# A change to a kernel

A Trainium2 kernel in Tile for eight cores. Each change is traced through the code before it is run; then its result is given, and at the end why.

## The inputs

From the reference program:

~~~python
D_MODEL = 1024
BATCH = 1
SEQ = 256
DEPTH = 2
CHUNK = 64
HEAD_DIM = 64
EPS = 1e-6
ATTN_HEADS = 8
ATTN_WIDTH = ATTN_HEADS * HEAD_DIM
LEFT_CHUNKS = 8
BAND_CHUNKS = LEFT_CHUNKS + 1
BAND_LEN = BAND_CHUNKS * CHUNK
MAX_REL = 128
REL_TABLE = MAX_REL + CHUNK
SSM_WIDTH = D_MODEL // 4
SSM_GROUP = 16
SSM_GROUPS = SSM_WIDTH // SSM_GROUP
SSM_STATE = 64
DT_MIN = 1e-3
DT_MAX = 1e-1
RET_HEADS = 4
RET_WIDTH = RET_HEADS * HEAD_DIM
ROPE_BASE = 10000.0
MIX_WIDTH = ATTN_WIDTH + SSM_WIDTH + RET_WIDTH
IN_WIDTH = 3 * ATTN_WIDTH + SSM_WIDTH + 4 * RET_WIDTH
N_GROUPS = 4
EXPERTS_PER_GROUP = 8
N_EXPERTS = N_GROUPS * EXPERTS_PER_GROUP
TOP_K = 2
EXPERT_FF = 256
kernel_name = "hybrid_streaming_encoder_hmoe"
~~~

The reference program's inputs, by name, type and shape, before any split over the cores:

~~~text
x: bfloat16 [1, 256, 1024]
c: bfloat16 [1, 1024]
norm1_g: bfloat16 [2, 1024]
norm2_g: bfloat16 [2, 1024]
w_ada: bfloat16 [2, 1024, 6144]
b_ada: bfloat16 [2, 6144]
w_in: bfloat16 [2, 1024, 2816]
attn_rel_bias: bfloat16 [2, 8, 192]
ssm_a_re: bfloat16 [2, 16, 64]
ssm_a_im: bfloat16 [2, 16, 64]
ssm_log_dt: bfloat16 [2, 16]
ssm_b_re: bfloat16 [2, 16, 64, 16]
ssm_b_im: bfloat16 [2, 16, 64, 16]
ssm_c_re: bfloat16 [2, 16, 16, 64]
ssm_c_im: bfloat16 [2, 16, 16, 64]
ssm_d: bfloat16 [2, 256]
ssm_w_glu: bfloat16 [2, 256, 256]
ssm_b_glu: bfloat16 [2, 256]
ret_gn_g: bfloat16 [2, 256]
w_out: bfloat16 [2, 1024, 1024]
moe_w_group: bfloat16 [2, 1024, 4]
moe_b_group: bfloat16 [2, 4]
moe_w_expert: bfloat16 [2, 1024, 32]
moe_b_expert: bfloat16 [2, 32]
moe_w_gate: bfloat16 [2, 32, 1024, 256]
moe_w_up: bfloat16 [2, 32, 1024, 256]
moe_w_down: bfloat16 [2, 32, 256, 1024]
final_g: bfloat16 [1024]
~~~

## The kernel

This version passes the check below. Parts that the changes do not touch are left out, as marked.

~~~python
import math
import numpy as np
import ml_dtypes
import concourse.bass as bass
from concourse import mybir
BF = mybir.dt.bfloat16
F32 = mybir.dt.float32
I32 = mybir.dt.int32
E = mybir.EngineType
A = mybir.ActivationFunctionType
O = mybir.AluOpType
X = mybir.AxisListType.X
RG = [list(range(8))]
CORES = ("core_a", "core_b", "hbm")
EPS = 1e-6
# ... lines 16 to 21 stand in the diff
        "c": (None, CORES),
        "w_ada": (None, CORES, None),
# ... lines 24 to 37 left out
def _tables():
    bf = ml_dtypes.bfloat16
    ident = np.eye(128, dtype=np.float32)
# ... lines 41 to 58 left out
    trow = np.broadcast_to(np.arange(256, dtype=np.float32), (128, 256))
# ... lines 60 to 62 left out
    cst = np.concatenate([ident, ones, trow, perm, ct, st, anti, mask, tri, full, slot], 1).astype(bf)
# ... lines 64 to 75 left out
def kernel(tc, ins, outs):
# ... lines 77 to 84 left out
    V, S, G, PE, SP = nc.vector, nc.scalar, nc.gpsimd, nc.tensor, nc.sync
    sync = mybir.DependencyInfo(mybir.DependencyClass.Sync, mybir.DependencyReason.DATA)
    def tt(o, a, b, op, e=None):
        return (e or V).tensor_tensor(out=o, in0=a, in1=b, op=op)
    def ts(o, a, s1, op0, s2=None, op1=None, e=None):
        kw = {} if op1 is None else dict(op1=op1)
        return (e or V).tensor_scalar(out=o, in0=a, scalar1=s1, scalar2=s2, op0=op0, **kw)
    def stt(o, a, s, b, op0, op1):
        return V.scalar_tensor_tensor(out=o, in0=a, scalar=s, in1=b, op0=op0, op1=op1)
# ... lines 94 to 98 left out
    ):
        def ps(dt=F32, name="ps"):
            return pm.tile([128, 512 if dt == F32 else 1024], dt, name=name, tag="ps")
        modp = [kp.tile([128, 8, n], F32, name=f"modp{i}") for i, n in enumerate((16, 32, 48))]
# ... lines 103 to 107 left out
        cwk = [kp.tile([128, 2, 4], BF, name=f"cwk{l}") for l in range(2)]
        mrv = [[kp.tile([128, 8, 64], BF, name=f"mrv{l}{j}") for j in range(4)] for l in range(2)]
        hT1 = [[kp.tile([128, 4, 256], BF, name=f"hT1_{l}{j}") for j in range(2)] for l in range(2)]
        fin = [kp.tile([128, 2, 512], BF, name=f"fin{j}") for j in range(2)]
        shared = [t[:] for t in modp + yta + yts + ytr + sum(h2k, []) + msk + cwk + sum(mrv, []) + hT1[0] + hT1[1] + fin]
        with tc.collective(replica_groups=RG, shared_outs=shared, sems=len(shared)) as cc:
            nsem = [0]
            def xchg(dst, src, **kw):
                sem = cc.sems[nsem[0]]
                nsem[0] += 1
                inc = cc.remote_dma_broadcast_einops(dst, src, remote_sem=sem, **kw)
                cc.wait_inc(sem, inc, acquire=[dst])
            paced = []
            WINDOW = 3
            def pload(o, i):
                d = SP.dma_start(out=o, in_=i)
                if len(paced) >= WINDOW:
                    tc.add_manual_dep(d.ins, paced[-WINDOW].ins.name, sync, reason="pace")
                paced.append(d)
                return d
            wada = kp.tile([128, 6144], BF, name="wada", tag="wada")
# ... lines 129 to 133 left out
            cst = kp.tile([128, 2304], BF, name="cst")
# ... lines 135 to 141 left out
            rb = kp.tile([2, 192], BF, name="rb")
            bgl = kp.tile([1, 2, 256], BF, name="bgl")
            bglu = kp.tile([1, 2, 256], BF, name="bglu")
            epst = kp.tile([128, 1], F32, name="epst")
            G.memset(epst[:], EPS)
            nhalf = kp.tile([128, 2], F32, name="nhalf")
            G.memset(nhalf[:], -0.5)
            onesrow = kp.tile([1, 32], BF, name="onesrow")
# ... lines 150 to 155 left out
            are = kp.tile([128, 2], BF, name="are")
            aim = kp.tile([128, 2], BF, name="aim")
            ldt = kp.tile([128, 2], BF, name="ldt")
            G.dma_start(out=are[:], in_=ins["ssm_a_re"][:, :, :].rearrange("l g p -> (g p) l"))
            for g in range(2):
                G.dma_start(out=ldt[g * 64:(g + 1) * 64, :],
                            in_=bass.AP(ins["ssm_log_dt"][:, :].tensor, g, [[0, 64], [2, 2]]))
            G.dma_start(out=aim[:], in_=ins["ssm_a_im"][:, :, :].rearrange("l g p -> (g p) l"))
            ident, ones = cst[:, 0:128], cst[:, 128:256]
            trow, perm = cst[:, 256:512], cst[:, 512:640]
# ... lines 166 to 188 stand in the diff
            dd = kp.tile([32, 2], BF, name="dd")
            dec = kp.tile([128, 384], BF, name="dec")
            gng = kp.tile([128, 2, 32], BF, name="gng")
            gnh = kp.tile([128, 2, 32], F32, name="gnh")
            def setup_loads():
                for j, nm in enumerate(("re", "im")):
                    G.dma_start(out=br[:, :, j, :], in_=ins["ssm_b_" + nm][:, :, :, :].rearrange("l g p c -> (g p) l c"))
                for j, nm in enumerate(("re", "im")):
                    for g in range(2):
                        G.dma_start(out=cb[g * 16:(g + 1) * 16, :, j, g * 64:(g + 1) * 64],
                                    in_=ins["ssm_c_" + nm][:, g].rearrange("l c p -> c l p"))
                G.dma_start(out=dd[:], in_=ins["ssm_d"][:, :].rearrange("l p -> p l"))
                G.dma_start(out=gng[:], in_=bass.AP(ins["ret_gn_g"][:, :].tensor, 0, [[0, 128], [32, 2], [1, 32]]))
                G.tensor_scalar(out=bglu[:], in0=bgl[:], scalar1=0.5, scalar2=None, op0=O.mult)
                G.tensor_scalar(out=gnh[:], in0=gng[:], scalar1=0.5, scalar2=None, op0=O.mult)
            dmy = kp.tile([128, 4], F32, name="dmy")
            mod = kp.tile([128, 96], F32, name="mod")
            bada = kp.tile([128, 96], F32, name="bada")
            gvec = kp.tile([128, 40], F32, name="gvec")
# ... lines 208 to 210 left out
            def mod_send(i, w, c0, n):
                p = ps(name="pmod")
                for j in range(n):
# ... lines 214 to 221 stand in the diff
            def make_scale(l, which):
# ... lines 223 to 232 stand in the diff
                if pre is not None:
                    pre()
                for j in range(2):
                    S.activation(out=sq[:, 4 * j:4 * j + 4], in_=xT[:, 4 * j:4 * j + 4], func=A.Square)
# ... lines 237 to 243 stand in the diff
                xs = wk.tile([128, 8, 32], F32, name="nxs")
                for j in range(2):
                    q = slice(4 * j, 4 * j + 4)
# ... lines 247 to 270 stand in the diff
                    if l == 0:
                        mod_recv(0, 0, 16)
                    else:
                        mod_recv(2, 48, 48)
                    return make_scale(l, 0)
                h1b = [kp.tile([128, 4, 32], BF, name=f"h1b{l}{j}") for j in range(2)]
                last = norm(xT, ss, [t[:] for t in h1b], nwarm=(26 if l == 0 else 16), reload=reload)
# ... lines 278 to 304 stand in the diff
                G.tensor_copy(s3[:, 256:512], s2[:, 0:256])
                cosT.append(c2)
                ssA.append(s2)
                ssB.append(s3)
            def ssm_weights(l):
# ... lines 310 to 333 left out
            def attn_bias(l):
                p = ps()
                PE.matmul(p[:, 0:256], lhsT=anti, rhs=hk[:, l, 128:384], start=True, stop=True)
                PE.matmul(p[:, 256:512], lhsT=anti, rhs=hk[:, l, 0:256], start=True, stop=True)
                b = kp.tile([128, 512], BF, name=f"bias{l}")
                tt(b[:], p[:], mask, O.add)
                return b
            th = kp.tile([128, 1], F32, name="cth")
            S.activation(out=th[:], in_=ccol[:], func=A.Tanh, scale=0.5)
            cf = kp.tile([128, 1], F32, name="cf")
            ts(cf[:], ccol[:], 0.5, O.mult)
            stt(cond[:], th[:], 1.0, cf[:], O.add, O.mult)
# ... lines 346 to 393 stand in the diff
            t1_, t2_, t3_ = small("t1_"), small("t2_"), small("t3_")
            tt(wr[:], nr[:], lamr[:], O.mult)
            tt(t1_[:], ni[:], lami[:], O.mult)
            tt(t2_[:], ni[:], lamr[:], O.mult)
            tt(t3_[:], nr[:], lami[:], O.mult)
            tt(wr[:], wr[:], t1_[:], O.add)
# ... lines 400 to 403 left out
            ssmw, bias = [], []
# ... lines 405 to 416 left out
            def load_mid(l):
                wo = kp.tile([128, 8, 1024], BF, name="wo", tag="wo")
                wg = kp.tile([128, 2, 256], BF, name="wglu", tag="wglu")
                for h in range(4):
                    pload(wo[:, h, :], ins["w_out"][l, 0:512].rearrange("(q h) f -> q h f", h=4)[:, h, :])
                for h in range(2):
                    pload(wo[:, 6 + h, :], ins["w_out"][l, 768:1024].rearrange("(q h) f -> q h f", h=2)[:, h, :])
                pload(wg[:], ins["ssm_w_glu"][l].rearrange("(q h) f -> q h f", h=2))
# ... lines 425 to 431 stand in the diff
                    d_ = kp.tile([128, 2, 1024], BF, name="md", tag=f"md{e}")
# ... lines 433 to 439 stand in the diff
                    ws.append((gu, d_))
                return ws
            load_wada(0, 2048, 4096)
            mid = load_mid(0)
            load_router()
            moew = load_moe(0)
# ... lines 446 to 451 stand in the diff
                for k0 in (0, 4):
                    for p_, n, c in ((prq, 128, 128), (pu, 32, 416), (pqk, 128, 0)):
# ... lines 454 to 456 left out
                S.copy(out=rq[:], in_=prq[:, 0:256])
                u_ = wk.tile([32, 256], BF, name="u_")
                S.copy(out=u_[:], in_=pu[0:32, 0:256])
                psw = ps(name="psw")
                PE.matmul(psw[:, 0:256], lhsT=perm, rhs=rq[:], start=True, stop=True)
                q_ = wk.tile([64, 256], BF, name="q_")
                k_ = wk.tile([64, 256], BF, name="k_")
                S.activation(out=q_[:], in_=pqk[0:64, 0:256], func=A.Copy, scale=0.125)
# ... lines 465 to 472 stand in the diff
                    for i in range(2):
                        for k in range(8):
                            PE.matmul(ptm[:, i * 256:i * 256 + 160], lhsT=rhs(k)[:, i * 128:(i + 1) * 128],
                                      rhs=w[:, k, 256:416], start=(k == 0), stop=(k == 7))
# ... lines 477 to 482 stand in the diff
                PE.matmul(pb[:, 256:512], lhsT=bT[:, 128:256], rhs=u_[:], start=True, stop=True)
                qr = wk.tile([64, 256], BF, name="qr")
                kr = wk.tile([64, 256], BF, name="kr")
                tt(qr[:], r0[0:64, :], r1[0:64, :], O.add)
                tt(kr[:], r0[64:128, :], r1[64:128, :], O.add)
                if l == 0:
                    bias.append(attn_bias(0))
                b_ = wk.tile([128, 512], BF, name="b_", tag="b_")
# ... lines 491 to 501 left out
                z0 = wk.tile([128, 512], BF, name="z0", tag="z0")
                z1 = wk.tile([128, 512], BF, name="z1", tag="z1")
                z = wk.tile([128, 512], BF, name="z", tag="z")
                x0 = wk.tile([128, 512], BF, name="x0", tag="x0")
                x1 = wk.tile([128, 512], BF, name="x1", tag="x1")
                def scan(j):
                    c = slice(j * 256, (j + 1) * 256)
                    tt(z0[:, c], z0[:, c], z1[:, c], O.add)
                    V.tensor_tensor_scan(out=z[:, c], data0=rr[:, l:l + 1].to_broadcast([128, 256]),
# ... lines 511 to 528 stand in the diff
                PE.matmul(pyr[:, 0:64], lhsT=inn[:, 0:128], rhs=vv[:, 0, 64:128], start=True, stop=True)
# ... lines 530 to 553 stand in the diff
                py = ps(name="py")
                PE.matmul(py[0:32, 0:256], lhsT=dg[:], rhs=u_[:], start=True, stop=False)
                PE.matmul(py[0:32, 0:256], lhsT=cT[:, 2, :], rhs=x1[:, 0:256], start=False, stop=False)
                PE.matmul(py[0:32, 0:256], lhsT=cT[:, 0, :], rhs=x0[:, 0:256], start=False, stop=False)
                PE.matmul(py[0:32, 0:256], lhsT=cT[:, 2, :], rhs=x0[:, 256:512], start=False, stop=False)
                PE.matmul(py[0:32, 0:256], lhsT=cT[:, 1, :], rhs=x1[:, 256:512], start=False, stop=True)
# ... lines 560 to 576 left out
                stt(s1_[:], s0[:], 1.0, py[0:32, 0:256], O.add, O.mult)
                yrT = wk.tile([32, 256], BF, name="yrT")
                V.tensor_copy(yrT[:], pyt[0:32, 0:256])
                send(2, yrT)
                ya = wk.tile([64, 256], BF, name="ya")
                S.copy(out=ya[:], in_=pya[0:64, 0:256])
# ... lines 583 to 598 stand in the diff
                first = [True]
                def oproj(h, r_, last=False):
                    for m in range(8):
# ... lines 602 to 618 stand in the diff
                stt(ys2[:], sg[:].rearrange("p (a b) -> p a b", a=2), 1.0, ys[:], O.add, O.mult)
                S.activation(out=dmy[0:1, 0:1], in_=sg[0:1, 0:1], func=A.Sqrt, scale=0.0)
                for h in range(2):
# ... lines 622 to 646 stand in the diff
                gm = wk.tile([32, 8], F32, name="gm")
                V.reduce_max(out=gm[:, 0:1], in_=pr[0:32, 0:4], axis=X)
                mk = wk.tile([32, 4], F32, name="mk")
                ts(mk[:], pr[0:32, 0:4], gm[:, 0:1], O.is_ge, -1.0, O.add)
                em = wk.tile([32, 4, 8], F32, name="em")
                stt(em[:], mk[:].unsqueeze(2).to_broadcast([32, 4, 8]), 1e30,
                    pr[0:32, 4:36].rearrange("p (g e) -> p g e", g=4), O.mult, O.add)
                em2 = em[:].rearrange("p g e -> p (g e)")
                m8 = wk.tile([32, 8], F32, name="m8")
                V.max(out=m8[:], in_=em2)
# ... lines 657 to 667 stand in the diff
                mk8 = msk[l][:].rearrange("p h e -> p (h e)")
                pp = ps(name="pp")
# ... lines 670 to 675 left out
                oh = wk.tile([128, 2, 4, CAP], BF, name="oh")
# ... lines 677 to 696 stand in the diff
                        for k in range(2 * j, 2 * j + 2):
# ... lines 698 to 701 left out
                hc = [wk.tile([128, 2, 256], BF, name=f"hc{j}", tag=("b_", "z0", "z1", "z")[j]) for j in range(4)]
                for j in range(4):
                    o, i_ = hc[j][:].rearrange("p a b -> p (a b)"), pgt[j][:]
                    if j % 2 == 0:
# ... lines 706 to 716 stand in the diff
                        tt(woh[:, h], oh[:, h], cwk[l][:, h, :].unsqueeze(2).to_broadcast([128, 4, CAP]), O.mult, e=G)
                    pot = ps(BF, name="pot")
                    for a in range(2):
                        for h in range(2):
                            PE.transpose(pot[:, (a * 2 + h) * 128:(a * 2 + h + 1) * 128],
                                         woh[:, h, 2 * a:2 * a + 2, :].rearrange("p e c -> p (e c)"), ident)
                    for a in range(2):
                        S.copy(out=ohT[:, a, :].rearrange("p (s h q) -> p h s q", s=8, h=2),
                               in_=pot[:, a * 256:(a + 1) * 256].rearrange("p (h s q) -> p h s q", h=2, s=8))
                def gate_up(e):
                    gu = moew[e][0]
# ... lines 728 to 741 left out
                def down(a, pair, py2):
                    for n in range(2):
                        for ft in range(2):
                            for i in range(2):
                                PE.matmul(py2[n][i * CAP:(i + 1) * CAP, :], lhsT=pair[i][:, ft, :],
# ... lines 747 to 753 stand in the diff
                def scatter(y_, a, acc):
                    for m in range(8):
                        PE.matmul(acc[m // 2][:, (m % 2) * 256:(m % 2 + 1) * 256],
                                  lhsT=y_[m // 4][:, (m % 4) * 128:(m % 4 + 1) * 128], rhs=ohT[:, a, :],
                                  start=(a == 0 and m % 2 == 0), stop=(a == 1 and m % 2 == 1))
                hTf = kp.tile([128, 8, 2, 128], BF, name="hTf")
                def overflow(es, acc):
# ... lines 761 to 771 left out
                    for e in es:
                        gu, d_ = moew[e]
                        aT = wk.tile([128, 2, 8, 2, 16], BF, name="aT")
                        for h in range(2):
# ... lines 776 to 785 left out
                            for ft in range(2):
                                PE.transpose(pz[:, ft * 128:(ft + 1) * 128], o1[:, ft * 128:(ft + 1) * 128], ident)
                            V.tensor_copy(aT[:, :, :, h, :], pz[:, 0:256].rearrange("p (f s q) -> p f s q", f=2, s=8))
                        for ft in range(2):
                            for m in range(8):
                                PE.matmul(acc[m // 2][:, (m % 2) * 256:(m % 2 + 1) * 256],
                                          lhsT=d_[:, ft, m * 128:(m + 1) * 128],
# ... lines 793 to 802 stand in the diff
                acc = [ps(name=f"acc{j}") for j in range(4)]
                scatter(y0, 0, acc)
# ... lines 805 to 832 stand in the diff
                        for r in range(8):
                            PE.matmul(pz[:, i * 64:(i + 1) * 64], lhsT=ident, rhs=mrv[l][2 * j + i][:, r, :],
                                      start=(i == 0 and r == 0), stop=(i == 1 and r == 7))
# ... lines 836 to 844 stand in the diff
                    PE.transpose(p[0:32, k * 128:(k + 1) * 128], yb[:, 4 * j + k, :], ident)
                yo = kp.tile([32, 512], BF, name=f"yo{j}")
                if j == 0:
                    V.tensor_copy(yo[:], p[0:32, 0:512])
                else:
                    S.copy(out=yo[:], in_=p[0:32, 0:512])
                xchg(fin[j][:], yo[:], repeat="R (p h) f -> S (R p) h f", sizes=dict(p=16))
                SP.dma_start(out=out[0].rearrange("(q h) f -> q h f", h=2)[:, :, 512 * j:512 * j + 512], in_=fin[j][:])
~~~

## The check

Each version is built for the chip and then run in the instruction-level simulator with its race detector on. The run must end, and the outputs must be finite and agree with the reference within bounds. A version can fail by a data race, a semaphore race, a deadlock, NaN or inf, wrong values, a read of memory that it has not written, or a refusal by the build. The simulator fills memory that was never written with NaN and refuses most reads of bytes that still belong to an earlier tile. Tile gives a tile its slot at its first write; tiles of one tag take their slots in the order in which the code first writes them, while other ready work may be reordered; a deadlock over slots is found when the kernel is built. The race detector takes semaphore waits and drains, with what follows from them, as order. Queue order serves between TensorE's matmuls and transposes, except in the row-tile case below; on another engine it does not order a compute instruction's write after an earlier compute instruction's read, whatever the distance. It also counts as data races, when nothing orders them, two engines on one PSUM bank and 32-partition quadrant, reads included; two matmuls from different row tiles of one tiling mode into one bank and quadrant; and two Pool instructions in which different Q7 cores both read or both write the same 16 partitions, the cores being counted from each operand's start partition. A wait on an engine's compute instruction covers its earlier compute instructions. Most reads of SBUF or PSUM bytes last written under another tensor's name are refused, padding included.

## Change 1, to the kernel above

~~~diff
--- before.py
+++ after.py
@@ -16,6 +16,7 @@
 MAGIC = 12582912.0
 C1 = 6.28125
 C2 = 2.0 * math.pi - C1
+TWO_PI = 6.2831845
 CAP = 64
 def input_shard_spec():
     return {
@@ -166,23 +167,25 @@
             ct, st = cst[:, 640:896], cst[:, 896:1152]
             anti, mask = cst[:, 1152:1280], cst[:, 1280:1792]
             tri, full, slot = cst[:, 1792:1920], cst[:, 1920:2048], cst[:, 2048:2304]
-            def load_win(l, ld):
-                w = kp.tile([128, 8, 448], BF, name="win", tag="win")
+            win = [kp.tile([128, 8, 448], BF, name="win", tag="win")]
+            def load_win(l, ld, part=range(9)):
+                w = win[l]
                 src = ins["w_in"][l].rearrange("(k p) f -> p k f", p=128)
                 hp = pid // 2
                 own = hp * 64 + (pid % 2) * 32
                 oth = hp * 64 + (1 - pid % 2) * 32
-                for c0, n, off in (
+                cols = (
                     (128, 64, hp * 64 + 1792), (192, 64, hp * 64 + 2048), (416, 32, pid * 32 + 1536),
                     (0, 64, pid * 64), (64, 64, pid * 64 + 512),
                     (256, 64, pid * 64 + 1024), (320, 32, own + 2304), (352, 32, oth + 2304),
                     (384, 32, own + 2560),
-                ):
+                )
+                for i in part:
+                    c0, n, off = cols[i]
                     ld(w[:, :, c0:c0 + n], src[:, :, bass.ds(off, n)])
-                return w
-            win = load_win(0, lambda o, i: SP.dma_start(out=o, in_=i))
+            plain = lambda o, i: SP.dma_start(out=o, in_=i)
+            load_win(0, plain, range(3))
             SP.dma_start(out=rb[:], in_=ins["attn_rel_bias"][:, :, :].rearrange("l h n -> (l h) n"))
-            SP.dma_start(out=bgl[:], in_=ins["ssm_b_glu"][:, :].unsqueeze(0))
             rbx = kp.tile([2, 512], BF, name="rbx")
             hk = kp.tile([128, 2, 384], BF, name="hk")
             br = kp.tile([128, 2, 2, 16], BF, name="br")
@@ -214,8 +217,11 @@
                     PE.matmul(p[:, j:j + 1], lhsT=w[:, (c0 % 48 + j) * 128:(c0 % 48 + j + 1) * 128],
                               rhs=cond[:], start=True, stop=True)
                 m = kp.tile([128, n], F32, name=f"mods{i}")
-                V.tensor_copy(m[:], p[:, 0:n])
-                xchg(modp[i][:], m[:], repeat="R p f -> S p R f")
+                def go():
+                    last = V.tensor_copy(m[:], p[:, 0:n])
+                    xchg(modp[i][:], m[:], repeat="R p f -> S p R f")
+                    return last
+                return go
             def mod_recv(i, c0, n):
                 V.tensor_reduce(out=mod[:, c0:c0 + n], in_=modp[i][:].rearrange("p r j -> p j r"), axis=X, op=O.add)
                 tt(mod[:, c0:c0 + n], mod[:, c0:c0 + n], bada[:, c0:c0 + n], O.add)
@@ -223,10 +229,10 @@
                 sc = mod[:, l * 48 + which * 24 + 8: l * 48 + which * 24 + 16]
                 stt(scal[:, l * 2 + which, :], sc, 1.0, gvec[:, which * 16 + l * 8: which * 16 + l * 8 + 8], O.add, O.mult)
                 return scal[:, l * 2 + which, :], mod[:, l * 48 + which * 24: l * 48 + which * 24 + 8]
-            def warm(n, rhs):
+            def warm(n):
                 pw = ps(name="pw")
                 for i in range(n):
-                    PE.matmul(pw[:, 0:256], lhsT=ident, rhs=rhs, start=(i == 0), stop=(i == n - 1))
+                    PE.matmul(pw[:, 0:256], lhsT=ident, rhs=cst[:, 0:256], start=(i == 0), stop=(i == n - 1))
             def norm(xT, scale_shift, outs_bf, out_f=None, nwarm=0, pre=None, reload=A.Exp):
                 sq = wk.tile([128, 8, 32], BF, name="nsq")
                 p = ps(name="pn")
@@ -237,7 +243,7 @@
                     for k in range(4 * j, 4 * j + 4):
                         PE.matmul(p[:, 0:32], lhsT=ones, rhs=sq[:, k, :], start=(k == 0), stop=(k == 7))
                 if nwarm:
-                    warm(nwarm, sq[:].rearrange("p k t -> p (k t)"))
+                    warm(nwarm)
                 m = wk.tile([128, 32], F32, name="nms")
                 S.activation(out=m[:], in_=p[:, 0:32], func=A.Sqrt, bias=epst[:])
                 s, sh = scale_shift()
@@ -247,24 +253,28 @@
                     tt(xs[:, q], xT[:, q], s[:, q].unsqueeze(2).to_broadcast([128, 4, 32]), O.mult)
                 r = wk.tile([128, 32], F32, name="nrs")
                 V.reciprocal(out=r[:], in_=m[:])
-                S.activation(out=dmy[0:1, 1:2], in_=m[0:1, 0:1], func=reload, scale=0.0)
-                last = None
-                for j in range(2):
-                    q = slice(4 * j, 4 * j + 4)
-                    rb_ = r[:].unsqueeze(1).to_broadcast([128, 4, 32])
-                    if sh is None:
-                        tt(outs_bf[j], xs[:, q], rb_, O.mult)
-                        continue
-                    xr = wk.tile([128, 4, 32], F32, name=f"nxr{j}")
-                    shb = sh[:, q].unsqueeze(2).to_broadcast([128, 4, 32])
-                    tt(xr[:], xs[:, q], rb_, O.mult)
-                    if out_f is None:
-                        last = tt(outs_bf[j], xr[:], shb, O.add)
-                    else:
-                        hf = wk.tile([128, 4, 32], F32, name=f"nhf{j}")
-                        tt(hf[:], xr[:], shb, O.add)
-                        V.tensor_copy(outs_bf[j], hf[:])
-                        tt(out_f[:, q], hf[:], outs_bf[j], O.subtract, e=(G if j == 0 else V))
+                if reload is not None:
+                    S.activation(out=dmy[0:1, 1:2], in_=m[0:1, 0:1], func=reload, scale=0.0)
+                rb_ = r[:].unsqueeze(1).to_broadcast([128, 4, 32])
+                qs = [slice(4 * j, 4 * j + 4) for j in range(2)]
+                if sh is None:
+                    for j in range(2):
+                        tt(outs_bf[j], xs[:, qs[j]], rb_, O.mult)
+                    return None
+                xr = [wk.tile([128, 4, 32], F32, name=f"nxr{j}") for j in range(2)]
+                shb = [sh[:, q].unsqueeze(2).to_broadcast([128, 4, 32]) for q in qs]
+                for j in range(2):
+                    tt(xr[j][:], xs[:, qs[j]], rb_, O.mult)
+                if out_f is None:
+                    for j in range(2):
+                        last = tt(outs_bf[j], xr[j][:], shb[j], O.add)
+                    return last
+                for j in range(2):
+                    tt(xr[j][:], xr[j][:], shb[j], O.add)
+                for j in range(2):
+                    last = V.tensor_copy(outs_bf[j], xr[j][:])
+                for j in range(2):
+                    tt(out_f[:, qs[j]], xr[j][:], outs_bf[j], O.subtract, e=(G if j == 0 else V))
                 return last
             def send_h1(l, xT, reload=A.Exp):
                 def ss():
@@ -278,27 +288,30 @@
                 for j in range(2):
                     xchg(hT1[l][j][:], h1b[j][:], repeat="R p k t -> S p k (R t)")
                 return last
-            def sincos(outs_, phase, n):
-                for o, shift in outs_:
-                    f = wk.tile([128, 256], F32, name="scf", tag="scf", bufs=2)
-                    k_ = wk.tile([128, 256], F32, name="sck", tag="sck", bufs=2)
-                    if shift:
-                        ts(f[:, 0:n], phase, shift, O.add)
-                        src = f[:, 0:n]
-                    else:
-                        src = phase
-                    ts(k_[:, 0:n], src, MAGIC, O.add, MAGIC, O.subtract)
-                    tt(f[:, 0:n], src, k_[:, 0:n], O.subtract)
-                    ts(f[:, 0:n], f[:, 0:n], 0.4999999, O.min, -0.4999999, O.max)
-                    S.activation(out=o, in_=f[:, 0:n], func=A.Sin, scale=2 * math.pi)
             cosT, ssA, ssB = [], [], []
-            def ssm_tables(l):
-                ph = wk.tile([128, 256], F32, name="ph", tag="ph")
-                ts(ph[:], trow, fr[:, l:l + 1], O.mult)
+            def ssm_tables(l, extra=()):
                 c2 = kp.tile([128, 512], BF, name=f"cosT{l}")
                 s2 = kp.tile([128, 512], BF, name=f"sinA{l}")
                 s3 = kp.tile([128, 512], BF, name=f"sinB{l}")
-                sincos([(c2[:, 0:256], 0.25), (s2[:, 0:256], 0.0)], ph[:], 256)
+                jobs = [(o, s_, None) for o, s_ in extra] + [(c2[:, 0:256], 0.25, l), (s2[:, 0:256], 0.0, l)]
+                fs, ks = [], []
+                for i, (o, s_, l_) in enumerate(jobs):
+                    n = 2 if l_ is None else 256
+                    f = wk.tile([128, n], F32, name=f"scf{n}{i % 2}", tag=f"scf{n}{i % 2}")
+                    if l_ is None:
+                        ts(f[:], fr[:], s_, O.add)
+                    else:
+                        ts(f[:], trow, fr[:, l:l + 1], O.mult, s_, O.add)
+                    fs.append(f)
+                for i, (o, s_, l_) in enumerate(jobs):
+                    n = 2 if l_ is None else 256
+                    k_ = wk.tile([128, n], F32, name=f"sck{n}{i % 2}", tag=f"sck{n}{i % 2}")
+                    ts(k_[:], fs[i][:], MAGIC, O.add, MAGIC, O.subtract)
+                    ks.append(k_)
+                for f, k_ in zip(fs, ks):
+                    tt(f[:], f[:], k_[:], O.subtract)
+                for f, (o, s_, l_) in zip(fs, jobs):
+                    S.activation(out=o, in_=f[:], func=A.Sin, scale=TWO_PI)
                 G.tensor_copy(c2[:, 256:512], c2[:, 0:256])
                 ts(s2[:, 256:512], s2[:, 0:256], -1.0, O.mult, e=G)
                 G.tensor_copy(s3[:, 0:256], s2[:, 0:256])
@@ -346,48 +359,52 @@
             lamr, lami, dt = small("lamr"), small("lami"), small("dt")
             nr, ni, den, wr, wi, t0 = (small(n) for n in ("nr", "ni", "den", "wr", "wi", "t0"))
             ar, ai, rr, kk, fr = (small(n) for n in ("ar", "ai", "rr", "kk", "fr"))
+            go = mod_send(0, wada, 0, 16)
+            S.activation(out=dt[:], in_=ldt[:], func=A.Exp)
             V.tensor_copy(lamr[:], are[:])
-            V.tensor_copy(lami[:], aim[:])
-            S.activation(out=dt[:], in_=ldt[:], func=A.Exp)
-            mod_send(0, wada, 0, 16)
-            setup_loads()
-            tt(den[:], lamr[:], lamr[:], O.mult)
-            tt(t0[:], lami[:], lami[:], O.mult)
             tt(ar[:], lamr[:], dt[:], O.mult)
-            tt(ai[:], lami[:], dt[:], O.mult)
             S.activation(out=rr[:], in_=ar[:], func=A.Exp)
             S.activation(out=dmy[0:1, 0:1], in_=rr[0:1, 0:1], func=A.Sqrt, scale=0.0)
+            last = go()
+            def behind(o, i):
+                d = SP.dma_start(out=o, in_=i)
+                tc.add_manual_dep(d.ins, last.ins.name, sync, reason="behind the exchange")
+            load_win(0, behind, range(3, 9))
+            SP.dma_start(out=bgl[:], in_=ins["ssm_b_glu"][:, :].unsqueeze(0))
+            setup_loads()
             xT = kp.tile([128, 8, 32], F32, name="xT0")
             p = ps(BF)
             for k in range(8):
                 PE.transpose(p[:, k * 32:(k + 1) * 32], xown[:, k * 128:(k + 1) * 128], ident[0:32, 0:32])
             V.tensor_copy(xT[:], p[:, 0:256].rearrange("p (k t) -> p k t", k=8))
-            tt(den[:], den[:], t0[:], O.add)
-            ts(kk[:], ai[:], 1.0 / (2 * math.pi), O.mult)
             pT = ps(BF)
             PE.transpose(pT[:, 0:96], rowsA[:], ident[0:96, 0:96])
             PE.transpose(pT[:, 96:136], rowsB[:], ident[0:40, 0:40])
             V.tensor_copy(bada[:], pT[:, 0:96])
             V.tensor_copy(gvec[:], pT[:, 96:136])
+            V.tensor_copy(lami[:], aim[:])
+            tt(den[:], lamr[:], lamr[:], O.mult)
+            tt(ai[:], lami[:], dt[:], O.mult)
+            tt(t0[:], lami[:], lami[:], O.mult)
+            ts(kk[:], ai[:], 1.0 / (2 * math.pi), O.mult)
+            tt(den[:], den[:], t0[:], O.add)
             ts(kk[:], kk[:], MAGIC, O.add, MAGIC, O.subtract)
             V.reciprocal(out=den[:], in_=den[:])
+            last = send_h1(0, xT, reload=A.Sin)
             stt(fr[:], kk[:], -C1, ai[:], O.mult, O.add)
-            stt(fr[:], kk[:], -C2, fr[:], O.mult, O.add)
             V.tensor_copy(rbx[:, 0:127], rb[:, 0:1].to_broadcast([2, 127]))
             V.tensor_copy(rbx[:, 127:319], rb[:])
+            stt(fr[:], kk[:], -C2, fr[:], O.mult, O.add)
             V.tensor_copy(rbx[:, 319:512], rb[:, 191:192].to_broadcast([2, 193]))
             ts(fr[:], fr[:], 1.0 / (2 * math.pi), O.mult)
-            last = send_h1(0, xT, reload=A.Sin)
             d = SP.dma_start(out=cst[:, 512:1152], in_=cst_d[:, 512:1152])
             tc.add_manual_dep(d.ins, last.ins.name, sync, reason="behind the exchange")
             SP.dma_start(out=scr[:, :], in_=rbx[:])
             SP.dma_start(out=cst[:, 1152:1792], in_=cst_d[:, 1152:1792])
             SP.dma_start(out=dec[:], in_=dec_d[bass.ds(pid // 2, 1), :, :].rearrange("a p f -> p (a f)"))
             SP.dma_start(out=hk[:], in_=bass.AP(scr[0:2, 0:384].tensor, 0, [[1, 128], [512, 2], [1, 384]]))
-            ssm_tables(0)
             sn, cs = small("sn"), small("cs")
-            sincos([(sn[:], 0.0), (cs[:], 0.25)], fr[:], 2)
-            S.activation(out=dmy[0:1, 3:4], in_=cs[0:1, 0:1], func=A.Exp, scale=0.0)
+            ssm_tables(0, [(sn[:], 0.0), (cs[:], 0.25)])
             tt(nr[:], rr[:], cs[:], O.mult)
             tt(ni[:], rr[:], sn[:], O.mult)
             ts(nr[:], nr[:], -1.0, O.add)
@@ -425,7 +442,7 @@
                 for h in range(2):
                     pload(wo[:, 4 + h, :], ins["w_out"][l, 512:768].rearrange("(q h) f -> q h f", h=2)[:, h, :])
                 return wo, wg
-            def load_moe(l):
+            def load_moe(l, after=None):
                 ws = []
                 for e in range(4):
                     gu = kp.tile([128, 8, 2, 256], BF, name="mgu", tag=f"mgu{e}")
@@ -433,7 +450,9 @@
                     g_ = ins["moe_w_gate"][l, e].rearrange("(k p) f -> p k f", p=128)
                     u_ = ins["moe_w_up"][l, e].rearrange("(k p) f -> p k f", p=128)
                     for k in (0, 4):
-                        pload(gu[:, k:k + 4, 0, :], g_[:, k:k + 4, :])
+                        d = pload(gu[:, k:k + 4, 0, :], g_[:, k:k + 4, :])
+                        if after is not None:
+                            tc.add_manual_dep(d.ins, after.ins.name, sync, reason="behind the exchange")
                         pload(gu[:, k:k + 4, 1, :], u_[:, k:k + 4, :])
                     for ft in range(2):
                         pload(d_[:, ft, :], ins["moe_w_down"][l, e, ft * 128:(ft + 1) * 128, :])
@@ -446,6 +465,10 @@
             def mixers(l, hT, w, send):
                 def rhs(k):
                     return hT[k // 4][:, k % 4, :]
+                if l == 1:
+                    ssm_tables(1)
+                    ssmw.append(ssm_weights(1))
+                    bias.append(attn_bias(1))
                 prq = ps(name="prq")
                 pu = ps(name="pu")
                 pqk = ps(name="pqk")
@@ -465,8 +488,8 @@
                 r0 = wk.tile([128, 256], BF, name="r0")
                 r1 = wk.tile([128, 256], BF, name="r1")
                 tt(r0[:], rq[:], ct, O.mult)
+                V.tensor_copy(k_[:], pqk[64:128, 0:256])
                 tt(r1[:], psw[:, 0:256], st, O.mult)
-                V.tensor_copy(k_[:], pqk[64:128, 0:256])
                 ptm = ps(name="ptm")
                 ptm3 = ptm[:].rearrange("p (i f) -> p i f", i=2)
                 def token_major():
@@ -477,6 +500,7 @@
                 if l == 0:
                     token_major()
                     ssmw.append(ssm_weights(0))
+                S.activation(out=dmy[0:1, 3:4], in_=rr[0:1, 0:1], func=A.Exp, scale=0.0)
                 bT, cT, dg = ssmw[l]
                 pb = ps(name="pb")
                 PE.matmul(pb[:, 0:256], lhsT=bT[:, 0:128], rhs=u_[:], start=True, stop=True)
@@ -511,18 +535,18 @@
                                          data1=z0[:, c], initial=0.0, op0=O.mult, op1=O.add)
                 tt(z1[:, 0:256], b_[:, 256:512], ssA[l][:, 0:256], O.mult, e=G)
                 tt(z1[:, 256:512], b_[:, 0:256], ssA[l][:, 256:512], O.mult, e=G)
+                tt(z0[:], b_[:], cosT[l][:], O.mult)
                 mx = wk.tile([128, 2], F32, name="mx")
                 V.reduce_max(out=mx[:, 0:1], in_=pssc[:, 0:128], axis=X, negate=True)
                 V.reduce_max(out=mx[:, 1:2], in_=pssc[:, 256:512], axis=X, negate=True)
-                tt(z0[:], b_[:], cosT[l][:], O.mult)
                 inn = wk.tile([128, 384], BF, name="inn")
                 tt(inn[:], pin[:, 0:384], dec[:], O.mult)
-                vv = wk.tile([128, 2, 128], BF, name="vv")
-                S.copy(out=vv[:], in_=ptm3[:, :, 0:128])
                 P_ = wk.tile([128, 384], BF, name="P_")
                 sm = wk.tile([128, 2], F32, name="sm")
                 S.activation(out=P_[:, 0:128], in_=pssc[:, 0:128], func=A.Exp, bias=mx[:, 0:1], accum_out=sm[:, 0:1])
                 S.activation(out=P_[:, 128:384], in_=pssc[:, 256:512], func=A.Exp, bias=mx[:, 1:2], accum_out=sm[:, 1:2])
+                vv = wk.tile([128, 2, 128], BF, name="vv")
+                S.copy(out=vv[:], in_=ptm3[:, :, 0:128])
                 gt = wk.tile([128, 2, 32], F32, name="gt")
                 S.activation(out=gt[:], in_=ptm3[:, :, 128:160], func=A.Tanh, scale=0.5)
                 pyr = ps(name="pyr")
@@ -530,24 +554,25 @@
                 PE.matmul(pyr[:, 64:128], lhsT=inn[:, 128:256], rhs=vv[:, 0, 64:128], start=True, stop=False)
                 PE.matmul(pyr[:, 64:128], lhsT=inn[:, 256:384], rhs=vv[:, 1, 64:128], start=False, stop=True)
                 scan(0)
+                tt(x1[:, 0:256], z[:, 0:256], ssB[l][:, 0:256], O.mult, e=G)
                 V.reciprocal(out=sm[:], in_=sm[:])
-                tt(x1[:, 0:256], z[:, 0:256], ssB[l][:, 0:256], O.mult, e=G)
-                scan(1)
                 S.activation(out=P_[:, 0:128], in_=P_[:, 0:128], func=A.Copy, scale=sm[:, 0:1])
                 S.activation(out=P_[:, 128:384], in_=P_[:, 128:384], func=A.Copy, scale=sm[:, 1:2])
+                mv = wk.tile([128, 2, 2], F32, name="mv")
+                st6 = [wk.tile([128, 6], F32, name=f"st6{i}") for i in range(2)]
+                vr = wk.tile([128, 2], F32, name="vr")
+                rs = wk.tile([128, 2], F32, name="rs")
+                scan(1)
+                for i in range(2):
+                    V.bn_stats(out=st6[i][:], in_=pyr[:, i * 64:(i + 1) * 64])
+                tt(x0[:], z[:], cosT[l][:], O.mult)
+                for i in range(2):
+                    V.bn_aggr(out=mv[:, i, :], in_=st6[i][:])
+                tt(x1[:, 256:512], z[:, 256:512], ssB[l][:, 256:512], O.mult)
+                ts(vr[:], mv[:, :, 1], EPS, O.add)
+                G.tensor_tensor(out=rs[:], in0=vr[:], in1=nhalf[:], op=O.pow)
                 stt(gt[:], gt[:], 1.0, ptm3[:, :, 128:160], O.add, O.mult)
-                tt(gt[:], gt[:], gnh[:, l:l + 1, :].to_broadcast([128, 2, 32]), O.mult, e=G)
-                mv = wk.tile([128, 2, 2], F32, name="mv")
-                for i in range(2):
-                    st6 = wk.tile([128, 6], F32, name=f"st6{i}")
-                    V.bn_stats(out=st6[:], in_=pyr[:, i * 64:(i + 1) * 64])
-                    V.bn_aggr(out=mv[:, i, :], in_=st6[:])
-                vr = wk.tile([128, 2], F32, name="vr")
-                ts(vr[:], mv[:, :, 1], EPS, O.add)
-                rs = wk.tile([128, 2], F32, name="rs")
-                G.tensor_tensor(out=rs[:], in0=vr[:], in1=nhalf[:], op=O.pow)
-                tt(x0[:], z[:], cosT[l][:], O.mult)
-                tt(x1[:, 256:512], z[:, 256:512], ssB[l][:, 256:512], O.mult)
+                tt(gt[:], gt[:], gnh[:, l:l + 1, :].to_broadcast([128, 2, 32]), O.mult)
                 ppt = ps(BF, name="ppt")
                 for j in range(3):
                     PE.transpose(ppt[:, j * 128:(j + 1) * 128], P_[:, j * 128:(j + 1) * 128], ident)
@@ -583,16 +608,16 @@
                 send(0, ya)
                 S.activation(out=s1_[:], in_=s1_[:], func=A.Tanh, scale=4.0 * math.sqrt(2.0 / math.pi))
                 if l == 0:
-                    mod_send(1, wada, 16, 32)
+                    go = mod_send(1, wada, 16, 32)
                 stt(ysT[:], s1_[:], 1.0, py[0:32, 0:256], O.add, O.mult)
                 send(1, ysT)
+                if l == 0:
+                    go()
             for l in range(2):
                 def send(j, src):
                     dst, h = ((yta, 4), (yts, 2), (ytr, 2))[j]
                     xchg(dst[l][:], src[:], rearrange="R (p h) (S t) -> S (R p) h t", sizes=dict(p=16, t=32, h=h))
-                mixers(l, hT1[l], win, send)
-                if l == 0:
-                    ssm_tables(1)
+                mixers(l, hT1[l], win[l], send)
                 wo, wglu = mid
                 ya, ys, yr = yta[l], yts[l], ytr[l]
                 po = ps(name="po")
@@ -602,17 +627,17 @@
                         PE.matmul(po[:, m * 32:(m + 1) * 32], lhsT=wo[:, h, m * 128:(m + 1) * 128], rhs=r_,
                                   start=first[0], stop=(last and m == 7))
                         first[0] = False
-                for h in range(4):
-                    oproj(h, ya[:, h, :])
-                if l == 0:
-                    ssmw.append(ssm_weights(1))
-                    bias.append(attn_bias(1))
                 pg = ps(name="pg")
                 for m in range(2):
-                    PE.matmul(pg[:, m * 32:(m + 1) * 32], lhsT=bglu[:, l, m::2], rhs=onesrow[:], start=True, stop=False)
+                    PE.matmul(pg[:, m * 32:(m + 1) * 32], lhsT=bglu[:, l, m::2], rhs=onesrow[:], start=(m == 0), stop=False)
+                for h in range(2):
+                    oproj(h, ya[:, h, :])
+                for m in range(2):
                     for g in range(2):
                         PE.matmul(pg[:, m * 32:(m + 1) * 32], lhsT=wglu[:, g, m::2], rhs=ys[:, g, :],
-                                  start=False, stop=(g == 1))
+                                  start=False, stop=(m == 1 and g == 1))
+                for h in range(2, 4):
+                    oproj(h, ya[:, h, :])
                 sg = wk.tile([128, 64], F32, name="sg")
                 S.activation(out=sg[:], in_=pg[:, 0:64], func=A.Tanh)
                 ys2 = wk.tile([128, 2, 32], BF, name="ys2")
@@ -622,25 +647,32 @@
                     oproj(6 + h, yr[:, h, :])
                 for h in range(2):
                     oproj(4 + h, ys2[:, h, :], last=(h == 1))
+                warm(5)
                 if l == 0:
                     mod_recv(1, 16, 32)
                 xT1 = kp.tile([128, 8, 32], F32, name=f"x1T{l}")
-                for j in range(2):
-                    q = slice(4 * j, 4 * j + 4)
+                qs = [slice(4 * j, 4 * j + 4) for j in range(2)]
+                for j in range(2):
                     g1 = mod[:, l * 48 + 16 + 4 * j: l * 48 + 20 + 4 * j].unsqueeze(2).to_broadcast([128, 4, 32])
-                    tt(xT1[:, q], po[:, 128 * j:128 * j + 128].rearrange("p (k t) -> p k t", k=4), g1, O.mult)
-                    tt(xT1[:, q], xT1[:, q], xT[:, q], O.add)
+                    tt(xT1[:, qs[j]], po[:, 128 * j:128 * j + 128].rearrange("p (k t) -> p k t", k=4), g1, O.mult)
+                for j in range(2):
+                    tt(xT1[:, qs[j]], xT1[:, qs[j]], xT[:, qs[j]], O.add)
                 h2l = kp.tile([128, 8, 32], BF, name=f"h2l{l}")
                 h2b = kp.tile([128, 8, 32], BF, name=f"h2b{l}")
                 norm(xT1, lambda: make_scale(l, 1), [h2b[:, 0:4], h2b[:, 4:8]], h2l, nwarm=8)
                 if l == 0:
                     wada = kp.tile([128, 6144], BF, name="wada", tag="wada")
-                    win = load_win(1, pload)
+                    win.append(kp.tile([128, 8, 448], BF, name="win", tag="win"))
+                    load_win(1, pload)
                     load_wada(1, 0, 6144)
                     mid = load_mid(1)
                 pr = ps(name="pr")
                 for k in range(8):
                     PE.matmul(pr[0:32, 0:36], lhsT=h2b[:, k, :], rhs=wrt[:, l, k, :], start=(k == 0), stop=False)
+                pk = ps(BF, name="pk")
+                for k in range(8):
+                    PE.transpose(pk[0:32, k * 128:(k + 1) * 128], h2b[:, k, :], ident)
+                h2t = [wk.tile([32, 512], BF, name=f"h2t{j}") for j in range(2)]
                 PE.matmul(pr[0:32, 0:36], lhsT=onesrow[:], rhs=rbb[:, l, :], start=False, stop=False)
                 for k in range(8):
                     PE.matmul(pr[0:32, 0:36], lhsT=h2l[:, k, :], rhs=wrt[:, l, k, :], start=False, stop=(k == 7))
@@ -657,11 +689,7 @@
                 mks = kp.tile([32, 32], BF, name=f"mks{l}")
                 ts(mks[:], em2, m8[:, 1:2], O.is_ge)
                 xchg(msk[l][:], mks[:], rearrange="R (h p) (S e) -> S (R p) h e", sizes=dict(p=16, e=4))
-                pk = ps(BF, name="pk")
-                for k in range(8):
-                    PE.transpose(pk[0:32, k * 128:(k + 1) * 128], h2b[:, k, :], ident)
-                h2t = [wk.tile([32, 512], BF, name=f"h2t{j}") for j in range(2)]
-                warm(14, h2b[:].rearrange("p k t -> p (k t)"))
+                warm(5)
                 for j in range(2):
                     S.copy(out=h2t[j][:], in_=pk[0:32, j * 512:(j + 1) * 512])
                     xchg(h2k[l][j][:], h2t[j][:], repeat="R (h p) f -> S (R p) h f", sizes=dict(p=16))
@@ -677,20 +705,6 @@
                 for h in range(2):
                     tt(oh[:, h], slot.rearrange("p (e c) -> p e c", e=4),
                        sl[:, h * 4:h * 4 + 4].unsqueeze(2).to_broadcast([128, 4, CAP]), O.is_equal)
-                ts(gm[:, 1:2], gm[:, 0:1], -1.0, O.mult)
-                ts(gm[:, 4:5], m8[:, 0:1], -1.0, O.mult)
-                ge = wk.tile([32, 4], F32, name="ge")
-                S.activation(out=ge[:], in_=pr[0:32, 0:4], func=A.Exp, bias=gm[:, 1:2], accum_out=gm[:, 2:3])
-                ee = wk.tile([32, 32], F32, name="ee")
-                S.activation(out=ee[:], in_=em2, func=A.Exp, bias=gm[:, 4:5])
-                cw = wk.tile([32, 32], F32, name="cw")
-                stt(cw[:], em2, m8[:, 1:2], ee[:], O.is_ge, O.mult)
-                V.reduce_sum(out=gm[:, 3:4], in_=cw[:], axis=X)
-                tt(gm[:, 3:4], gm[:, 3:4], gm[:, 2:3], O.mult)
-                V.reciprocal(out=gm[:, 3:4], in_=gm[:, 3:4])
-                cwb = kp.tile([32, 32], BF, name=f"cwb{l}")
-                ts(cwb[:], cw[:], gm[:, 3:4], O.mult, 0.5, O.mult)
-                xchg(cwk[l][:], cwb[:], rearrange="R (h p) (S e) -> S (R p) h e", sizes=dict(p=16, e=4))
                 pgt = [ps(name=f"pgt{j}") for j in range(4)]
                 for j in range(4):
                     for h in range(2):
@@ -706,11 +720,25 @@
                         V.tensor_copy(o, i_)
                     else:
                         S.copy(out=o, in_=i_)
+                ts(gm[:, 1:2], gm[:, 0:1], -1.0, O.mult)
+                ts(gm[:, 4:5], m8[:, 0:1], -1.0, O.mult)
+                ge = wk.tile([32, 4], F32, name="ge")
+                S.activation(out=ge[:], in_=pr[0:32, 0:4], func=A.Exp, bias=gm[:, 1:2], accum_out=gm[:, 2:3])
+                ee = wk.tile([32, 32], F32, name="ee")
+                S.activation(out=ee[:], in_=em2, func=A.Exp, bias=gm[:, 4:5])
+                cw = wk.tile([32, 32], F32, name="cw")
+                stt(cw[:], em2, m8[:, 1:2], ee[:], O.is_ge, O.mult)
+                V.reduce_sum(out=gm[:, 3:4], in_=cw[:], axis=X)
+                tt(gm[:, 3:4], gm[:, 3:4], gm[:, 2:3], O.mult)
+                V.reciprocal(out=gm[:, 3:4], in_=gm[:, 3:4])
+                cwb = kp.tile([32, 32], BF, name=f"cwb{l}")
+                ts(cwb[:], cw[:], gm[:, 3:4], O.mult, 0.5, O.mult)
+                xchg(cwk[l][:], cwb[:], rearrange="R (h p) (S e) -> S (R p) h e", sizes=dict(p=16, e=4))
                 ov = wk.tile([128, 1], F32, name="ov")
                 V.reduce_max(out=ov[:], in_=pp[:, 8:12], axis=X)
                 ovi = wk.tile([128, 1], I32, name="ovi")
                 ts(ovi[:], ov[:], float(CAP) + 0.5, O.is_gt)
-                woh = wk.tile([128, 2, 4, CAP], BF, name="woh", tag="ph")
+                woh = wk.tile([128, 2, 4, CAP], BF, name="woh", tag="scf2561")
                 ohT = wk.tile([128, 2, 256], BF, name="ohT")
                 def scatter_matrix():
                     for h in range(2):
@@ -747,7 +775,7 @@
                                           rhs=moew[2 * a + i][1][:, ft, n * 512:(n + 1) * 512],
                                           start=(ft == 0), stop=(ft == 1))
                 def y_evac(py2, a):
-                    y_ = [wk.tile([128, 512], BF, name=f"yy{a}{n}", tag=("x0", "x1", "scf", "sck")[a * 2 + n], bufs=(1, 1, 2, 2)[a * 2 + n]) for n in range(2)]
+                    y_ = [wk.tile([128, 512], BF, name=f"yy{a}{n}", tag=("x0", "x1", "scf2560", "sck2560")[a * 2 + n]) for n in range(2)]
                     V.tensor_copy(y_[0][:], py2[0][:])
                     S.copy(out=y_[1][:], in_=py2[1][:])
                     return y_
@@ -793,10 +821,10 @@
                                           rhs=aT[:, ft].rearrange("p s h q -> p (s h q)"), start=False, stop=False)
                 a_0 = gate_up(0)
                 a_1 = gate_up(1)
-                scatter_matrix()
                 py2 = [ps(name=f"py2{n}") for n in range(2)]
                 a_2 = gate_up(2)
                 down(0, (a_0, a_1), py2)
+                scatter_matrix()
                 y0 = y_evac(py2, 0)
                 a_3 = gate_up(3)
                 py3 = [ps(name=f"py3{n}") for n in range(2)]
@@ -805,28 +833,27 @@
                 down(1, (a_2, a_3), py3)
                 y1 = y_evac(py3, 1)
                 if l == 0:
-                    mod_send(2, wada, 48, 48)
+                    go = mod_send(2, wada, 48, 48)
+                    go()
                 flag = nc.values_load(ovi[0:1, 0:1], engines=[E.PE, E.DVE, E.Activation],
                                       min_val=0, max_val=1, skip_runtime_bounds_check_because="a comparison gives 0 or 1")
                 for es in ((0, 1), (2, 3)):
                     with tc.If(flag > 0):
                         overflow(es, acc)
                 scatter(y1, 1, acc)
-                if l == 0:
-                    moew = load_moe(1)
                 g2o = l * 48 + 40
                 xT2 = kp.tile([128, 8, 32], F32, name=f"x2T{l}")
                 for j in range(4):
-                    msrc = wk.tile([128, 8, 2, 32], BF, name=f"msrc{j}", tag=f"msrc{j % 2}", bufs=2)
+                    msrc = wk.tile([128, 2, 8, 32], BF, name=f"msrc{j}", tag=f"msrc{j % 2}", bufs=2)
                     for k in range(2):
                         m = 2 * j + k
                         src = acc[j][:, k * 256:(k + 1) * 256].rearrange("p (s t) -> p s t", s=8)
                         if k == 0:
-                            ts(msrc[:, :, k, :], src, mod[:, g2o + m:g2o + m + 1], O.mult)
+                            ts(msrc[:, k], src, mod[:, g2o + m:g2o + m + 1], O.mult)
                         else:
-                            S.activation(out=msrc[:, :, k, :], in_=src, func=A.Copy, scale=mod[:, g2o + m:g2o + m + 1])
-                    xchg(mrv[l][j][:], msrc[:].rearrange("p s k t -> p s (k t)"), rearrange="R p S f -> S p R f")
-                S.activation(out=dmy[0:1, 2:3], in_=msrc[0:1, 0, 1, 0:1], func=A.Sqrt, scale=0.0)
+                            S.activation(out=msrc[:, k], in_=src, func=A.Copy, scale=mod[:, g2o + m:g2o + m + 1])
+                    xchg(mrv[l][j][:].rearrange("p r (k t) -> p r k t", k=2), msrc[:], rearrange="R p k S t -> S p R k t")
+                S.activation(out=dmy[0:1, 2:3], in_=msrc[0:1, 1, 0, 0:1], func=A.Sqrt, scale=0.0)
                 for j in range(2):
                     pz = ps(name="pz")
                     for i in range(2):
@@ -836,9 +863,10 @@
                     tt(xT2[:, 4 * j:4 * j + 4, :], pz[:, 0:128].rearrange("p (k t) -> p k t", k=4), xT1[:, 4 * j:4 * j + 4, :], O.add)
                 xT = xT2
                 if l == 0:
-                    send_h1(1, xT)
+                    last = send_h1(1, xT)
+                    moew = load_moe(1, last)
             yb = kp.tile([128, 8, 32], BF, name="yb")
-            norm(xT, lambda: (gvec[:, 32:40], None), [yb[:, 0:4], yb[:, 4:8]])
+            norm(xT, lambda: (gvec[:, 32:40], None), [yb[:, 0:4], yb[:, 4:8]], nwarm=3, reload=None)
             for j in range(2):
                 p = ps(BF)
                 for k in range(4):
~~~

### Trace

1. Hunks in order.
 - `TWO_PI` is added.
 - `win` becomes a list, and `load_win` takes `part`.
 - `mod_send` returns a closure `go`.
 - `warm` reads `cst[:, 0:256]`.
 - `norm` is split into stages, `nhf` is dropped, and `reload` may be None.
 - `sincos` is folded into `ssm_tables`, with tags `scf2560/1`, `sck2560/1`, `scf20/1`, `sck20/1`.
 - The startup order changes: `bgl`, `setup_loads`, and a gated second part of `win`.
 - `load_moe` takes `after`.
 - Layer 1 tables, SSM weights and bias move into `mixers(1)`.
 - Mixer instructions are reordered, and the `gt` product moves from Pool to Vector.
 - `pg` uses one start flag.
 - `pk` and the `cwb` block move.
 - `woh` and `yy` change tags, and `scatter_matrix` moves.
 - `msrc` becomes `[128, 2, 8, 32]`.
 - `load_moe(1)` moves behind `send_h1(1)`.

2. Split loading of `win`. `range(3)` writes columns 128-191, 192-255 and 416-447. `range(3, 9)` writes 0-63, 64-127, 256-319, 320-351, 352-383 and 384-415. Together that is 64·5 + 32·4 = 448, the whole row. Both parts come before `mixers(0)` in the code. `load_win(1, pload)` follows `win.append(...)`, so `win[1]` exists; its slot waits for the last reads of `win[0]`, all earlier in the code. No column is unwritten.

3. The gate on the second part. `behind` names `last`, a variable that is later reassigned. It is called at once, after `last = go()`, and `go` returns `V.tensor_copy(m[:], p[:, 0:n])`. Does that copy depend on a load placed behind it on SP? It needs the matmuls on `wada` and `cond`, both from earlier instructions, and not `win`. The wait has no cycle. `bgl` is loaded before `setup_loads()` reads it for `bglu`.

4. Deferred `go`. For i=1, `pmod` is written, then `ysT` and `send(1, ysT)` are issued, then `go()`. No `ps` tile is requested in between. The exchange order becomes 2, 0, 1, mod on every core, since the condition is only `l == 0`. Each call still takes a fresh `cc.sems[nsem[0]]`, and the number of calls is unchanged. No semaphore is shared or moved past the list's end.

5. `warm` with `cst[:, 0:256]`: those columns are `ident` and `ones`. The DMA for them is in left-out lines, but the first `norm` already reads `ones` in front of `warm`, and `xT` is transposed with `ident`. The moving operand is 256 BF columns, giving 1 KiB of fp32 in one bank. Legal.

6. `norm`. For j=0,1 `xr[j]` is written from `xs` and `rb_`, then shifted in place with identical access patterns, then copied to `outs_bf[j]`, then subtracted into `out_f`. Each read has its writer earlier. The Pool subtraction reads SBUF only. In the path of `send_h1`, `last` is the second `tt`, so the manual dependencies receive an instruction. The final call has `sh is None` and returns None, which nobody uses.

7. Sine range. Is dropping the clamp to ±0.4999999 dangerous? `k_` is the nearest integer through `MAGIC`, so |f| is at most 0.5, and 0.5 · 6.2831845 = 3.14159225, below pi. The changed factor alters the angle by about 1.3e-7 relative. `ts(f[:], trow, fr[:, l:l + 1], O.mult, s_, O.add)` is the old product followed by the old shift. It mixes a pointer scalar with an immediate, which the Trainium skill's VectorE page allows, since its dtype rule concerns two pointers.

8. Tags in `ssm_tables`. For l=0 the four jobs have i=0..3: `scf20`, `scf21`, `scf2560`, `scf2561`, and likewise for `sck`. For l=1 the two jobs take `scf2560` and `scf2561`. No tag occurs twice in one call, so with one slot no later tile waits on a reader behind it. `scf2560` then runs tables 0, `yy10` of layer 0, tables 1, `yy10` of layer 1. `scf2561` runs tables 0, `woh`, tables 1, `woh`. All have 1024 bytes per partition (256 fp32 or 512 BF). Every predecessor's last reader comes earlier in the code. Space falls: five 1 KiB slots become four plus four tiny ones.

9. Layer 1 preparation in `mixers(1)`. `cosT`, `ssmw` and `bias` are appended after their layer 0 entries, so index 1 is right, and `ssmw[l]` is read later. `attn_bias(1)` takes a `ps` tile and finishes with its own `tt`. `hk` and `fr` are long written.

10. Mixer reorder. `z0` is written before `scan(0)`; `x1[:, 0:256]` comes after scan 0; `x0` and `x1[:, 256:512]` come after scan 1. `vv` is copied before the `pyr` matmuls. Both `bn_stats` precede both `bn_aggr`, and `vr` follows them. `gt` and `gnh` are F32 SBUF tiles starting at partition 0, so Vector may take them. The new `Exp` on `rr` with scale 0 writes a cell nobody reads. Order holds.

11. `pg`. The m=0 bias matmul has start and clears the bank's bits. The m=1 bias matmul has start False; are columns 32-63 stale? The Trainium skill's PSUM page says `first_mm` clears the whole 2 KiB bank on the written quadrants, and a matmul without it overwrites where the bit is clear. Columns 0-31 and 32-63 are disjoint, with all 128 partitions written. Then `wglu` adds to both. The interleaved `oproj` uses another live tile, hence another bank. The value is bias plus product, as before.

12. PSUM pressure in the expert part. `pr` now lives until `ge`, past `pgt`. Live at the fourth `pgt`: `pr`, `pp` and four `pgt`, six in all, with `pk` already copied out. The pool's count is in left-out lines, but two 4-tile groups with neighbours already occur (`acc` with `py3`, six). `pk` transposes run inside the open `pr` group but in another bank, so `pr` keeps its bits. With `scatter_matrix` after `down(0)`, `py2` holds two banks while `pot` takes one, and no `acc` is live yet. Every release lies earlier in the code than the tile that needs it.

13. `cwb` moved. `gm`, `m8`, `em2` and `pr` are still intact. `cwk` is received before `scatter_matrix` reads it, and `ohT` is written before `scatter(y0, 0, acc)`. All cores send `h2k` before anyone needs it, so the later send makes no cycle.

14. `msrc`. `msrc[:, k]` is `[128, 8, 32]`, matching the view of `acc`. The exchange maps source `p k S t` to destination `p R k t`, with `mrv` viewed as `p r (k t) -> p r k t`. Element (k, t) of rank R lands at column 32k+t of row R, exactly as the old `(k t)` did. Runs are 32 elements, 64 bytes, as in the mixer `send` with t=32. Is a viewed destination accepted by the collective helper? It addresses the same bytes of the same shared tensor; the helper's own code is not printed, so a small doubt remains. The reader `mrv[l][2 * j + i][:, r, :]` still sees 64 columns in order.

15. `load_moe(1, last)`. `moew` is rebound after the layer 0 experts and both overflow blocks, which keep the old tiles. The gate is the last Vector add of `send_h1(1)`; neither that add nor the merge reads the new weights. Layer 1 reads `moew` in the next trip. No cycle.

16. Weighing: no step ends in a fault. The riskiest new accesses are the m=1 matmul into `pg` without start, closed by the bank-wide clear of `start=(m == 0)`, and the rearranged exchange, closed by `"R p k S t -> S p R k t"` giving the old layout. What remains is doubt over unseen helper checks. The forecast is that the version passes.

Verdict before the run: it passes the check (chance of passing: 87 in 100).

### Result

The version passed the check.

## Why change 1 passed

A near version read memory that it had not written, or went out of bounds:

~~~text
concourse.bass_interp.WorkerFailure: Worker process crashed during simulation: 1 (exit code 1), 2 (exit code 1), 3 (exit code 1), 4 (exit code 1), 5 (exit code 1), 6 (exit code 1), 7 (exit code 1), 8 (exit code 1)
Worker 1 raised RuntimeError: Attempt to read data for sbuf tensor rbx_185 (id: 56) accessed memory that's uninitialized
(The other workers' errors are in this exception's `raised`, and on stderr.)
~~~

From that version to this one:

~~~diff
--- before.py
+++ after.py
@@ -392,4 +392,10 @@
             V.reciprocal(out=den[:], in_=den[:])
             last = send_h1(0, xT, reload=A.Sin)
+            stt(fr[:], kk[:], -C1, ai[:], O.mult, O.add)
+            V.tensor_copy(rbx[:, 0:127], rb[:, 0:1].to_broadcast([2, 127]))
+            V.tensor_copy(rbx[:, 127:319], rb[:])
+            stt(fr[:], kk[:], -C2, fr[:], O.mult, O.add)
+            V.tensor_copy(rbx[:, 319:512], rb[:, 191:192].to_broadcast([2, 193]))
+            ts(fr[:], fr[:], 1.0 / (2 * math.pi), O.mult)
             d = SP.dma_start(out=cst[:, 512:1152], in_=cst_d[:, 512:1152])
             tc.add_manual_dep(d.ins, last.ins.name, sync, reason="behind the exchange")
@@ -398,10 +404,4 @@
             SP.dma_start(out=dec[:], in_=dec_d[bass.ds(pid // 2, 1), :, :].rearrange("a p f -> p (a f)"))
             SP.dma_start(out=hk[:], in_=bass.AP(scr[0:2, 0:384].tensor, 0, [[1, 128], [512, 2], [1, 384]]))
-            stt(fr[:], kk[:], -C1, ai[:], O.mult, O.add)
-            V.tensor_copy(rbx[:, 0:127], rb[:, 0:1].to_broadcast([2, 127]))
-            V.tensor_copy(rbx[:, 127:319], rb[:])
-            stt(fr[:], kk[:], -C2, fr[:], O.mult, O.add)
-            V.tensor_copy(rbx[:, 319:512], rb[:, 191:192].to_broadcast([2, 193]))
-            ts(fr[:], fr[:], 1.0 / (2 * math.pi), O.mult)
             sn, cs = small("sn"), small("cs")
             ssm_tables(0, [(sn[:], 0.0), (cs[:], 0.25)])
~~~

The riskiest place is the startup block, where the change moves the `rbx` fills from before `send_h1` to after it, close to their reader. Three copies fill the tile: columns 0-126, 127-318 and 319-511 (127 + 192 + 193 = 512). `SP.dma_start(out=scr[:, :], in_=rbx[:])` reads all 512 and comes after them, with the last `fr` step and one `cst` load between. Their source `rb` is loaded far earlier. So the DMA has a recorded writer for every byte, and Tile makes it wait. The `hk` load then reads `scr` after that write.

The near version holds the same three copies after the `hk` load, so the `scr` DMA precedes every write of `rbx` in the code. Tile orders a read only after writes already traced; a later write can only wait for the read. The DMA therefore read a tile nothing had filled, and the message says so: "sbuf tensor rbx_185 ... accessed memory that's uninitialized". The tile is named outright; the reading DMA is inferred as the only printed reader of `rbx`. The `fr` lines moved in the same group, but stay ahead of `ssm_tables(0, ...)` in both versions.

The rule is the check's own (no read of unwritten memory), combined with Tile's tracking of dependences in traced order.

On a chip. No chip run of this version is shown, and a pass in the simulator leaves that open.

The trace in hindsight. No step decided the case at its tightest spot: step 1 reduces the startup hunk to `bgl`, `setup_loads` and the gated `win` load, and no later step mentions `rbx` or `scr` (step 9 only says that `hk` is long written, without following where its data comes from), so the outcome was reached without closing the risk that the near version met. The remaining closures recount correctly: 448 columns in step 2, 3.14159225 in step 7, six live banks in step 12. Step 14's open doubt about the viewed `mrv` destination is settled for the build and the simulator by the pass. Steps 5 and 12 leaned partly on left-out lines (the `cst` load and the PSUM pool's count); the pass settles those for the simulator too.

To carry over. When a change moves the fills of a staging tile within a block of issued DMAs, check in code order that every column is written before the DMA that reads the tile: Tile makes a read wait only for writes traced earlier.
